# A change to a kernel

A Trainium2 kernel in raw Bass. Each change is traced through the code before it is run; then its result is given, and at the end why.

## The inputs

From the reference program:

~~~python
D_MODEL = 1024
BATCH = 1
SEQ = 1024
DEPTH = 1
DEC_BATCH = 8
DEC_SEQ = 1
PAST_LEN = 2048
PAGE_SIZE = 128
NSA_HEADS = 8
NSA_KV_HEADS = 2
NSA_GROUP = NSA_HEADS // NSA_KV_HEADS
HEAD_DIM = 64
ROPE_DIM = HEAD_DIM // 4
ROPE_THETA = 500000.0
CMP_BLOCK = 32
CMP_STRIDE = 16
SEL_BLOCK = 64
SEL_TOPN = 16
WINDOW = 512
Q_BLOCK = 128
FORCE_BONUS = 1000.0
N_NSA_ROWS = 4
DN_HEADS = 4
DN_HEAD_DIM = 128
DN_WIDTH = DN_HEADS * DN_HEAD_DIM
DN_CONV = 4
DN_CHUNK = 64
N_GROUPS = 4
EXPERTS_PER_GROUP = 8
N_EXPERTS = N_GROUPS * EXPERTS_PER_GROUP
TOP_K = 2
D_EXPERT = 512
MOE_BLOCK = 128
EPS = 1e-6
NSA_Q_COLS = NSA_HEADS * HEAD_DIM
NSA_KV_COLS = NSA_KV_HEADS * HEAD_DIM
SPLIT_SIZES = (NSA_Q_COLS,) + (NSA_KV_COLS,) * 6 + (NSA_HEADS * 3, 3 * DN_WIDTH, DN_HEADS, DN_HEADS, DN_WIDTH, D_MODEL, D_MODEL)
IN_COLS = sum(SPLIT_SIZES)
kernel_name = 'hybrid_nsa_gdn_hmoe_step'
~~~

The reference program's inputs, by name, type and shape:

~~~text
x_prompt: float32 [1, 1024, 1024]
x_sample: float32 [8, 1, 1024]
cache_nsa: float32 [1, 160, 128, 4, 2, 64]
page_table: int32 [8, 16]
state_win: float32 [1, 8, 512, 2, 2, 64]
state_dn_conv: float32 [1, 8, 3, 1536]
state_dn_S: float32 [1, 8, 4, 128, 128]
norm_mix: float32 [1, 1024]
w_in: float32 [1, 1024, 5408]
q_norm: float32 [1, 64]
k_norm: float32 [1, 3, 64]
cmp_pos: float32 [1, 2, 32, 64]
w_cmp: float32 [1, 2, 32, 64, 64]
dn_conv_w: float32 [1, 4, 1536]
dn_A_log: float32 [1, 4]
dn_dt_bias: float32 [1, 4]
dn_norm: float32 [1, 128]
w_proj_a: float32 [1, 512, 1024]
w_proj_b: float32 [1, 512, 1024]
w_out: float32 [1, 1024, 1024]
norm_ffn: float32 [1, 1024]
w_router_g: float32 [1, 1024, 4]
b_router_g: float32 [1, 4]
w_router_e: float32 [1, 1024, 32]
b_router_e: float32 [1, 32]
w_gate: float32 [1, 32, 1024, 512]
w_up: float32 [1, 32, 1024, 512]
w_down: float32 [1, 32, 512, 1024]
~~~

## The kernel

This version passes the check below. Parts that the changes do not touch are left out, as marked.

~~~python
from contextlib import ExitStack
import numpy as np
import concourse.bass as bass
from concourse import mybir
F32 = mybir.dt.float32
I32 = mybir.dt.int32
ALU = mybir.AluOpType
ACT = mybir.ActivationFunctionType
AX = mybir.AxisListType
P = 128
D = 1024
KD = D // P
# ... lines 13 to 15 left out
NT = TP // P
# ... lines 17 to 28 left out
NCP = 63
# ... lines 30 to 33 left out
Q0, KC0, VC0, KS0, VS0, KW0, VW0, NG0 = 0, 512, 640, 768, 896, 1024, 1152, 1280
# ... lines 35 to 37 left out
    cols, where, at = [], {}, 0
    def put(name, a):
        nonlocal at
        full = np.zeros((P, int(np.prod(a.shape[1:]))), np.float32)
        full[:a.shape[0]] = a.reshape(a.shape[0], -1)
        cols.append(full)
        where[name] = (at, full.shape[1])
        at += full.shape[1]
# ... lines 46 to 81 left out
    return np.concatenate(cols, axis=1).astype(np.float32), where
# ... lines 83 to 88 left out
    def at(self, name, offset, shape, dt=F32):
        self.n += 1
        return self.nc.alloc_sbuf_tensor_at(f"{name}_{self.n}", shape, dt, offset=offset)
# ... lines 92 to 105 left out
        self.L, self.start, self.end = L, start, end
# ... lines 107 to 120 left out
A_FREE = A_OA + DH * TT * 4
# ... lines 122 to 127 left out
A_SMALL = A_END - 4096
# ... lines 129 to 131 left out
        sem = L.signals.named("")
        x_loaded = [sem(f"n_x_loaded{i}") for i in range(3)]
        gain_loaded, squares_done, rs_ready, xn_ready, tp_done, ht_done, dve_step = map(
            sem, ("n_gain_loaded", "n_squares_done", "n_rs_ready", "n_xn_ready", "n_tp_done", "n_ht_done", "n_dve_step"))
# ... lines 136 to 141 left out
        rows = [P] * NT + [TS]
        block = ctx.enter_context(nc.Block())
        @block.sync
        def _(sp):
            sp.dma_start(g[:, :], gain.rearrange("(k p) -> p k", p=P), allow_slow_non_contiguous=True).then_inc(gain_loaded, 16)
            for t, n in enumerate(rows):
                if t >= 3:
                    sp.wait_ge(xn_ready, t - 2)
                src = x_p[0, t * P:(t + 1) * P, :] if t < NT else x_s[:, 0, :]
                sp.dma_start(x[0:n, t % 3, :], src).then_inc(x_loaded[t % 3], 16)
        @block.scalar
        def _(act):
            for t, n in enumerate(rows):
                act.wait_ge(x_loaded[t % 3], 16 * (t // 3 + 1))
                if t >= 1:
                    act.wait_ge(squares_done, t)
                nc.scalar.activation(junk[0:n, :], x[0:n, t % 3, :], ACT.Square, accum_out=ss[0:n, t:t + 1]).then_inc(squares_done, 1)
        @block.gpsimd
        def _(pool):
            for t, n in enumerate(rows):
                pool.wait_ge(squares_done, t + 1)
                pool.tensor_scalar(ss[0:n, t:t + 1], ss[0:n, t:t + 1], 1.0 / D, EPS, ALU.mult, ALU.add).then_inc(dve_step, 1)
                pool.wait_ge(dve_step, t + 1)
                pool.tensor_tensor(rs[0:n, t:t + 1], ss[0:n, t:t + 1], C["mhalf"][0:n, 0:1], ALU.pow).then_inc(rs_ready, 1)
# ... lines 166 to 197 left out
        sem = L.signals.named("")
# ... lines 199 to 205 left out
        units = []
        for c, (pieces, at) in enumerate(loads):
# ... lines 208 to 220 left out
        counts, done = [], [0, 0]
        for c, (pieces, _) in enumerate(loads):
# ... lines 223 to 227 left out
        block = ctx.enter_context(nc.Block())
# ... lines 229 to 254 left out
        def _(act):
            for i, (c, rows, n, m, t, dst) in enumerate(units):
                if i % 2 == 0:
                    act.wait_ge(mm_done, i + 1)
                    nc.scalar.copy(dst, source(i, c, rows, n)).then_inc(act_copied, 1)
        @block.vector
        def _(dve):
            for i, (c, rows, n, m, t, dst) in enumerate(units):
                if i % 2 == 1:
                    dve.wait_ge(mm_done, i + 1)
                    nc.vector.tensor_copy(dst, source(i, c, rows, n)).then_inc(dve_copied, 1)
class Steps:
    def __init__(self, engine, semaphore):
        self.engine, self.semaphore, self.n = engine, semaphore, 0
    def __call__(self, ins):
        self.n += 1
        ins.then_inc(self.semaphore, 1)
        self.engine.wait_ge(self.semaphore, self.n)
def block_conv(nc, L, PS, C, state_conv, conv_w, dnT, convT, out_conv_p, out_conv_s):
    NC = 12
    NR = 4 + 3 * TS
    ctx = ExitStack()
    with ctx:
        sem = L.signals.named("")
        rows_loaded, rows_tp, rows_copied, tail_tp, tail_copied, stored, conv_done, silu_done, sq_done, sum_done, sum_copied, root_done, diag_done, bcast_done, unit_done, dve_step = map(
            sem, ("c_rows_loaded", "c_rows_tp", "c_rows_copied", "c_tail_tp", "c_tail_copied", "c_stored", "c_conv_done",
                  "c_silu_done", "c_sq_done", "c_sum_done", "c_sum_copied", "c_root_done", "c_diag_done", "c_bcast_done", "c_unit_done", "c_dve_step"))
        rows = L.at("conv_rows", A_OB, [NR, NC * P])
# ... lines 283 to 288 left out
        units = [(c, j, t0, n) for c in range(8) for j, (t0, n) in enumerate(((0, 512), (512, 512), (TP, TS)))]
        block = ctx.enter_context(nc.Block())
# ... lines 291 to 303 left out
                ins = nc.tensor.transpose(PS[0][:, c * NR:(c + 1) * NR], rows[0:NR, c * P:(c + 1) * P], C["ident"][0:NR, 0:NR])
            ins.then_inc(rows_tp, 1)
            for c in range(NC):
                ins = nc.tensor.transpose(PS[1 + c // 4][0:3 + TS, (c % 4) * P:(c % 4 + 1) * P], dnT[:, c, TP - 3:TT], C["ident"][:, :])
# ... lines 308 to 372 left out
                    ins = nc.gpsimd.tensor_tensor(diag[:, u % 2], C["ident"].unsqueeze(1).to_broadcast([P, 4, P]),
                                                  rn[:, 32 * j + c:32 * j + 32:8].unsqueeze(2).to_broadcast([P, 4, P]), ALU.mult)
                else:
                    ins = nc.gpsimd.tensor_tensor(diag[0:TS, u % 2, 0, 0:TS], C["ident"][0:TS, 0:TS],
                                                  rn[0:TS, 64 + c:65 + c].to_broadcast([TS, TS]), ALU.mult)
                ins.then_inc(diag_done, 1)
        @block.scalar
        def _(act):
            act.wait_ge(tail_tp, 1)
            for c in range(NC):
                act.wait_ge(conv_done, c + 1)
                nc.scalar.activation(dnT[:, c, :], acc[:, c % 2, :], ACT.Silu).then_inc(silu_done, 1)
# ... lines 385 to 387 left out
        sem = L.signals.named("")
        loaded, dve_step, act_step = map(sem, ("d_loaded", "d_dve_step", "d_act_step"))
# ... lines 390 to 392 left out
        block = ctx.enter_context(nc.Block())
        cases = ((P, NT, R[:, :, RAB:RAB + 4], R[:, :, RAB + 4:RZ], ab_p), (TS, 1, Rs[:, RAB:RAB + 4].unsqueeze(1), Rs[:, RAB + 4:RZ].unsqueeze(1), ab_s))
        @block.sync
        def _(sp):
            sp.dma_start(par[:, 0:4], A_log.unsqueeze(0).to_broadcast([P, 4])).then_inc(loaded, 16)
            sp.dma_start(par[:, 4:8], dt_bias.unsqueeze(0).to_broadcast([P, 4])).then_inc(loaded, 16)
# ... lines 399 to 426 left out
        sem = L.signals.named("g_")
        gates_done, rows_tp, grow_done, kk_done, qk_done = map(sem, ("gates", "rows_tp", "grow", "kk", "qk"))
        w_done, w_copied, z_done, tu_done, mask_done, first_mask, t_init = map(sem, ("w", "w_copied", "z", "tu", "mask", "first_mask", "t_init"))
        first_tp, wT_done, wT_copied, vnew_done, vnew_copied, o_done, qs_scaled, s_done, s_ready = map(
            sem, ("first_tp", "wT", "wT_copied", "vnew", "vnew_copied", "o", "qs_scaled", "s", "s_ready"))
        d_in, d_exp, a_ready, qkd_ready, kv_ready, o_ready, dve_step, col_done, s_stored, small_ready = map(
            sem, ("d_in", "d_exp", "a_ready", "qkd_ready", "kv_ready", "o_ready", "dve_step", "col", "s_stored", "small"))
        t, u = Region(L, A_OA, A_END - 512), Region(L, A_OB, A_R)
        H4 = [P, DH, P]
        tg, D1, D2, Tm, Wb, wT, vnew, S, o, Bf = (t(n, H4) for n in ("tg", "D1", "D2", "T", "W", "wT", "vnew", "S", "o", "B_first"))
# ... lines 437 to 447 left out
        block = ctx.enter_context(nc.Block())
        bc = lambda m: m.unsqueeze(1).to_broadcast(H4)
        col = lambda m: m.unsqueeze(2).to_broadcast(H4)
# ... lines 451 to 464 left out
                    nc.tensor.transpose(PS[0][:, hs[h]], dnT[:, 4 + h, tok(c)], C["ident"])
                for h in heads:
                    ins = nc.tensor.transpose(PS[1][:, hs[h]], dnT[:, 8 + h, tok(c)], C["ident"])
# ... lines 468 to 481 left out
                    ins = nc.tensor.transpose(PS[3][:, hs[h]], Bf[:, h, :], C["ident"])
# ... lines 483 to 559 left out
                nc.gpsimd.tensor_tensor(Tm[:, :, :], bc(C["ident"]), Bf[:, :, :], ALU.subtract).then_inc(t_init, 1)
# ... lines 561 to 602 left out
                nc.vector.scalar_tensor_tensor(Um[i][:, :, :], v4(PS[3]), -1.0, bc(C["ident"]), ALU.mult, ALU.add).then_inc(tu_done, 1)
# ... lines 604 to 680 left out
        def _(sp):
            sp.wait_ge(s_ready, NT + 1)
            sp.dma_start(S_out.rearrange("h d e -> d h e"), S[:, :, :]).then_inc(s_stored, 16)
            sp.wait_ge(s_stored, 16)
def block_delta_sample(nc, L, PS, C, state_S, dnT, ab_s, Os, S_out):
    ctx = ExitStack()
    with ctx:
        sem = L.signals.named("e_")
        S_loaded = sem("S_loaded")
        S_stored = [sem("S_stored0"), sem("S_stored1")]
        diag_done, row_done, row_ready, kS_done, v_ready, vdiag_done, vb_done, T1_done, S_ready, o_done, o_copied, otp_done, dve_step = map(
# ... lines 692 to 705 left out
        block = ctx.enter_context(nc.Block())
# ... lines 707 to 718 left out
                nc.gpsimd.tensor_tensor(rdiag[:, i], C["ident"][0:TS, 0:TS].unsqueeze(1).to_broadcast([TS, DH, TS]),
                                        ab_s[0:TS, 0, 4 * i:4 * i + 4].unsqueeze(2).to_broadcast([TS, DH, TS]), ALU.mult).then_inc(diag_done, 1)
# ... lines 721 to 724 left out
                nc.gpsimd.tensor_tensor(diag[:, b % 2], C["ident"].unsqueeze(1).to_broadcast([P, DH, P]),
                                        vn[:, :, b].unsqueeze(2).to_broadcast([P, DH, P]), ALU.mult).then_inc(vdiag_done, 1)
# ... lines 727 to 750 left out
                ins = nc.tensor.transpose(PS[4][0:TS, h * P:(h + 1) * P], oT[:, h, :], C["ident"])
            ins.then_inc(otp_done, 1)
        @block.scalar
        def _(act):
            act.wait_ge(row_done, 1)
            nc.scalar.activation(row[:, 0], PS[3][:, 0:32].rearrange("p (h b) -> p h b", h=DH), ACT.Exp).then_inc(row_ready, 1)
            nc.scalar.copy(row[:, 1], PS[3][:, 32:64].rearrange("p (h b) -> p h b", h=DH)).then_inc(row_ready, 1)
# ... lines 758 to 781 left out
def block_delta_gate(nc, L, PS, C, dnT, Os, R, Rs, dn_norm, obT):
    ctx = ExitStack()
    with ctx:
        sem = L.signals.named("h_")
        loaded, silu_done, zg_done, sq_done, ss_done, mean_done, r_done, y_done, tp_done, copied, dve_step = map(
# ... lines 787 to 793 left out
        tiles = [(c, P, dnT[:, 8:12, c * P:(c + 1) * P], R[:, c, RZ:RW].rearrange("p (h n) -> p h n", h=DH)) for c in range(NT)]
        tiles.append((NT, TS, Os[:, :].rearrange("p (h n) -> p h n", h=DH), Rs[:, RZ:RW].rearrange("p (h n) -> p h n", h=DH)))
        block = ctx.enter_context(nc.Block())
        @block.sync
        def _(sp):
            sp.dma_start(gain[:, :], dn_norm.unsqueeze(0).to_broadcast([P, P])).then_inc(loaded, 16)
        @block.scalar
        def _(act):
            for c, n, o, z in tiles:
                nc.scalar.activation(z, z, ACT.Silu).then_inc(silu_done, 1)
            for c, n, o, z in tiles:
                act.wait_ge(tp_done, c + 1)
                nc.scalar.copy(obT[:, :, c * P:c * P + n], PS[c % 2][:, :].rearrange("p (h n) -> p h n", h=DH)[:, :, 0:n]).then_inc(copied, 1)
# ... lines 807 to 842 left out
                    ins = nc.tensor.transpose(PS[c % 2][:, h * P:h * P + n], y[0:n, c % 2, h, :], C["ident"][0:n, 0:n])
                ins.then_inc(tp_done, 1)
GROUPS = ((Q0, 8, 0), (KS0, 2, 8), (KW0, 2, 10))
def block_qk(nc, L, PS, C, q_norm, k_norm, state_win, R, Rs, gates_p, gates_s, qT, kT, kv_p, kv_s, win_p, win_s):
    ctx = ExitStack()
    with ctx:
        sem = L.signals.named("q_")
        loaded, sq_done, ss_done, mean_done, r_done, gain_ready, x_done, xg_done, rope_done, tp_done, act_copied, dve_copied, stored, passed, dve_step = map(
            sem, ("loaded", "sq", "ss", "mean", "r", "gain", "x", "xg", "rope", "tp", "act_copied", "dve_copied", "stored", "passed", "dve_step"))
        T = Region(L, A_MID, A_OA)
# ... lines 853 to 855 left out
        T = Region(L, A_FREE, A_SMALL)
# ... lines 857 to 860 left out
        block = ctx.enter_context(nc.Block())
# ... lines 862 to 934 left out
                    ins = nc.tensor.transpose(PS[2 * (c % 2)][:, j * P:j * P + n], pair, C["ident"][0:n, 0:n])
# ... lines 936 to 939 left out
                    ins = nc.tensor.transpose(PS[2 * (c % 2) + 1][:, j * P:j * P + n], x[:, at:at + P], C["ident"][0:n, 0:n])
                ins.then_inc(tp_done, 1)
        @block.scalar
        def _(act):
            nc.scalar.activation(gates_p[:, :, :], R[:, :, NG0:RAB], ACT.Sigmoid)
            nc.scalar.activation(gates_s[:, :], Rs[:, NG0:RAB], ACT.Sigmoid)
            for c, n, x in cases:
                act.wait_ge(tp_done, 2 * c + 1)
                nc.scalar.copy(qT[:, :, c * P:c * P + n], PS[2 * (c % 2)][:, :].rearrange("p (j n) -> p j n", j=4)[:, :, 0:n]).then_inc(act_copied, 1)
# ... lines 949 to 954 left out
def block_compress_prompt(nc, L, PS, C, cmp_pos, w_cmp, kT, cpos, kv_cmp):
    ctx = ExitStack()
    with ctx:
# ... lines 958 to 961 left out
        W = L.at("m_w", A_OA, [P, 2, 8, 2, 64])
        T = Region(L, A_FREE, A_SMALL)
        pos = T("m_pos", [32, P])
        posT = T("m_posT", [P, 32])
        X = T("m_X", [P, 2, 2, 64])
# ... lines 967 to 969 left out
        def _(sp):
            sp.dma_start(pos[:, :], cmp_pos.rearrange("i (q t) d -> (i q) (t d)", t=2)).then_inc(pos_loaded, 16)
            for i in range(2):
                for g in range(2):
                    for a in range(2):
                        sp.dma_start(Wg[64 * g:64 * g + 64, i, :, a, :], w_cmp[i, 16 * a:16 * a + 16].rearrange("l d e -> d l e")).then_inc(w_loaded, 16)
        @block.scalar
        def _(act):
            load_pair_weights(nc, act, w_cmp, W, pair_loaded)
            act.wait_ge(half_done, 1)
            v = PS[8].rearrange("p (b n) -> p b n", b=8)[:, 2:4, 0:128].rearrange("p g (i n) -> p g i n", i=2)
            nc.scalar.copy(X[64:P, :, :, 0:NCP], v[64:P, :, :, 1:NCP + 1]).then_inc(x_copied, 1)
        @block.tensor
        def _(pe):
            pe.wait_ge(pos_loaded, 16)
            nc.tensor.transpose(PS[0][:, 0:32], pos[:, :], C["ident"][0:32, 0:32]).then_inc(pos_tp, 1)
            pe.wait_ge(w_loaded, 128)
            for i in range(2):
                for l in range(16):
                    for g in range(2):
                        rows = slice(64 * g, 64 * g + 64)
                        ins = nc.tensor.matmul(PS[2 + g][:, 64 * i:64 * i + 64], Wg[rows, i, l, :, :].rearrange("p a e -> p (a e)"),
                                               kT[rows, 2 + i, l:l + 16 * NCP + 1:16], start=(l == 0), stop=(l == 15))
# ... lines 993 to 1002 left out
            for i in range(2):
                for g in range(2):
                    ins = nc.tensor.matmul(PS[4][0:NCP, P * i + 64 * g:P * i + 64 * g + 64], X[:, g, i, 0:NCP], twin[:, :], start=True, stop=True)
            ins.then_inc(kv_done, 1)
        @block.vector
        def _(dve):
            nc.vector.tensor_tensor(twin[:, :], C["ident"][:, 0:64], C["ident"][:, 64:P], ALU.add).then_inc(twin_ready, 1)
# ... lines 1010 to 1013 left out
            nc.vector.tensor_copy(X[0:64, :, :, 0:NCP], v[0:64, :, :, 0:NCP]).then_inc(x_copied, 1)
# ... lines 1015 to 1020 left out
            for i in range(2):
                nc.vector.tensor_tensor(kv_cmp[0:NCP, i, :], PS[4][0:NCP, P * i:P * i + P], cpos[0:NCP, i, :], ALU.add)
def block_cmp_norm(nc, L, PS, C, k_gain, n, B, kc, kcT, base, end, bank=0):
    ctx = ExitStack()
    with ctx:
        sem = L.signals.named(f"r{B}_")
        loaded, mean_done, r_done, k_ready, tp_done, copied, dve_step = map(sem, ("loaded", "mean", "r", "k_ready", "tp", "copied", "dve_step"))
        T = Region(L, base, end)
        gain = T("r_gain", [P, HD])
        sq = T("r_sq", [P, 2 * B, HD])
        mean, r = T("r_mean", [P, 2 * B]), T("r_r", [P, 2 * B])
        rot = [T(f"r_rot{i}", [P, 2 * B, ROT]) for i in range(4)]
# ... lines 1033 to 1035 left out
        def _(sp):
            sp.dma_start(gain[:, :], k_gain.unsqueeze(0).to_broadcast([P, HD])).then_inc(loaded, 16)
        @block.gpsimd
        def _(pool):
            pool.wait_ge(mean_done, 1)
            nc.gpsimd.tensor_tensor(r[0:n, :], mean[0:n, :], C["mhalf"][0:n, 0:1].to_broadcast([n, 2 * B]), ALU.pow).then_inc(r_done, 1)
        @block.vector
        def _(dve):
            step = Steps(dve, dve_step)
            step(nc.vector.tensor_tensor(sq[0:n], x, x, ALU.mult))
            step(nc.vector.tensor_reduce(mean[0:n, :], sq[0:n], AX.X, ALU.add))
# ... lines 1047 to 1056 left out
            nc.vector.tensor_tensor(rc, b, cos, ALU.mult)
            step(nc.vector.tensor_tensor(rd, a, sin, ALU.mult))
            nc.vector.tensor_tensor(a, ra, rb, ALU.subtract)
            nc.vector.tensor_tensor(b, rc, rd, ALU.add).then_inc(k_ready, 1)
            for s in range(B):
                dve.wait_ge(tp_done, s + 1)
                nc.vector.tensor_copy(kcT[:, s, 0:n], PS[bank + s % 2][:, 0:n]).then_inc(copied, 1)
        @block.tensor
        def _(pe):
            pe.wait_ge(k_ready, 1)
            for s in range(B):
                if s >= 2:
                    pe.wait_ge(copied, s - 1)
                nc.tensor.transpose(PS[bank + s % 2][:, 0:n], kc[:, s, :], C["ident"][0:n, 0:n]).then_inc(tp_done, 1)
def block_attend_prompt(nc, L, PS, C, qT, kT, kcT, kv_cmp, R, gates, oaT):
    NWT = WIN // P
    SEL, WINB, CMP, PW = 0, TP, TP + (NWT + 1) * P, TP + (NWT + 1) * P + 64
# ... lines 1074 to 1231 stand in the diff
        sem = L.signals.named("w_")
        zeroed, qbd_ready, loaded, other_loaded, tp_done, act_copied, dve_copied, s_done, new_done = map(
            sem, ("zeroed", "qbd", "loaded", "other_loaded", "tp", "act_copied", "dve_copied", "s", "new"))
        kw = L.at("w_k", A_R, [P, TS, WIN // P, P])
        kwT = L.at("w_kT", A_R + 16384, [P, TS, WIN])
        block = ctx.enter_context(nc.Block())
        @block.sync
        def _(sp):
            for b in range(TS):
                sp.dma_start(kw[:, b], state_win[b, :, 0:P].rearrange("(t p) c -> p t c", p=P)).then_inc(loaded, 16)
            sp.dma_start(pages[:, :], page_table.rearrange("(a b) n -> a (b n)", a=1)).then_inc(other_loaded, 16)
            sp.dma_start(g64[:, :], gates_s[:, :].rearrange("b (h i) -> b h i", i=3)).then_inc(other_loaded, 16)
            sp.wait_ge(other_loaded, 32)
        @block.gpsimd
        def _(pool):
            nc.gpsimd.memset(qbd[:, :, :], 0.0).then_inc(zeroed, 1)
            pool.wait_ge(zeroed, 1)
            for b in range(TS):
                nc.gpsimd.tensor_copy(qbd[0:64, b, 8 * b:8 * b + 4], qT[0:64, :, TP + b])
                ins = nc.gpsimd.tensor_copy(qbd[64:P, b, 8 * b + 4:8 * b + 8], qT[64:P, :, TP + b])
            ins.then_inc(qbd_ready, 1)
        @block.tensor
        def _(pe):
            pe.wait_ge(loaded, 16 * TS)
            for b in range(TS):
                if b >= 4:
                    pe.wait_ge((act_copied, dve_copied)[b % 2], (b - 4) // 2 + 1)
                for t in range(WIN // P):
                    ins = nc.tensor.transpose(PS[b % 4][:, t * P:(t + 1) * P], kw[:, b, t, :], C["ident"])
                ins.then_inc(tp_done, 1)
            pe.wait_ge(qbd_ready, 1)
            for b in range(TS):
                nc.tensor.matmul(PS[5][0:64, 0:2], qbd[:, b, :], kT[:, 0:2, TP + b], start=(b == 0), stop=(b == TS - 1))
# ... lines 1265 to 1267 left out
            ins.then_inc(s_done, 1)
        @block.scalar
        def _(act):
            for b in range(0, TS, 2):
                act.wait_ge(tp_done, b + 1)
                nc.scalar.copy(kwT[:, b, :], PS[b % 4]).then_inc(act_copied, 1)
        @block.vector
        def _(dve):
            for b in range(1, TS, 2):
                dve.wait_ge(tp_done, b + 1)
                nc.vector.tensor_copy(kwT[:, b, :], PS[b % 4]).then_inc(dve_copied, 1)
            dve.wait_ge(s_done, 1)
# ... lines 1280 to 1283 left out
def block_cache_keys(nc, L, PS, C, cache, pages, w_cmp, cpos, qbd, kcs, vcs):
    HP = NPAGE // 2
    ctx = ExitStack()
    with ctx:
        sem = L.signals.named("k_")
        loaded = [sem(f"loaded{i}") for i in range(3)]
        twin_ready, w_loaded, tp_done, act_copied, dve_copied, half_done, x_act, x_dve, s_done, kv_done, c_copied = map(
            sem, ("twin", "w_loaded", "tp", "act_copied", "dve_copied", "half", "x_act", "x_dve", "s", "kv", "c_copied"))
        X_ = Region(L, A_R, A_RS)
        W = X_("k_w", [P, 2, 8, 2, 64])
        T2 = [X_(f"k_T2{i}", [P, 2, 2, 8, P]) for i in range(2)]
        T3 = [X_(f"k_T3{i}", [P, PAST]) for i in range(2)]
        stage = [L.at(f"k_stage{i}", A_DN + 12288 * i, [P, HP, 3, P]) for i in range(3)]
        Y = Region(L, A_DN + 36864, A_OA - 2080)
        X = Y("k_X", [P, 4, P])
# ... lines 1299 to 1302 left out
        def copies(engine, parity, done):
            def copy(b, n):
                half, q = n // 6, n % 6
                engine.wait_ge(tp_done, QS * b + n + 1)
                src = PS[4 + n % 2]
                put = nc.scalar.copy if parity == 0 else nc.vector.tensor_copy
                at = 1024 * half + 512 * (q % 2)
                if b >= 2:
                    engine.wait_ge(half_done if q < 4 else s_done, b - 1)
                if q < 4:
                    s = src.rearrange("p (h q t) -> p t q h", q=8, t=2)
                    for g in range(2):
                        for t in range(2):
                            ins = put(T2[b % 2][64 * t:64 * t + 64, q // 2, g, :, at // 16:at // 16 + 32], s[64 * g:64 * g + 64, t])
                else:
                    ins = put(T3[b % 2][:, at:at + 512], src)
                ins.then_inc(done, 1)
            def halves(b):
                engine.wait_ge(half_done, b + 1)
                if b:
                    engine.wait_ge(kv_done, b)
                v = PS[6].rearrange("p (c n) -> p c n", c=4)
                if parity == 0:
                    nc.scalar.copy(X[64:P, :, 0:NCS], v[64:P, :, 1:NCS + 1]).then_inc(x_act, 1)
                else:
                    nc.vector.tensor_copy(X[0:64, :, 0:NCS], v[0:64, :, 0:NCS]).then_inc(x_dve, 1)
            def sums(b):
                engine.wait_ge(kv_done, b + 1)
# ... lines 1331 to 1341 left out
        def _(act):
            load_pair_weights(nc, act, w_cmp, W, w_loaded)
            copies(act, 0, act_copied)
        @block.sync
        def _(sp):
            for s, (b, half) in enumerate(steps):
                if s >= 3:
                    sp.wait_ge(tp_done, 6 * (s - 2))
# ... lines 1350 to 1353 left out
        def _(pe):
            def turn(b, n):
# ... lines 1356 to 1380 left out
            def scores(b, c):
                ins = nc.tensor.matmul(PS[c][0:64, :], qbd[:, b, :], T3[b % 2][:, 512 * c:512 * c + 512], start=(b == 0), stop=(b == TS - 1))
                if c == 3:
                    ins.then_inc(s_done, 1)
# ... lines 1385 to 1406 left out
        def _(dve):
            nc.vector.tensor_tensor(twin[:, :], C["ident"][:, 0:64], C["ident"][:, 64:P], ALU.add).then_inc(twin_ready, 1)
            copies(dve, 1, dve_copied)
def block_attend_sample(nc, L, PS, C, cache, pages, state_win, kcsT, vcs, qbd, snew, g64, sw, Rs, oaT):
    ctx = ExitStack()
    with ctx:
        sem = L.signals.named("b_")
        v_loaded, pool_v_loaded, vw_loaded = sem("v_loaded"), sem("pool_v_loaded"), sem("vw_loaded")
        c_done, grouped, g_copied, imp_done, ct_done, ct_copied, pd_done, pd_copied, pt_done, act_pt, dve_pt, o_done = map(
            sem, ("c", "grouped", "g_copied", "imp", "ct", "ct_copied", "pd", "pd_copied", "pt", "act_pt", "dve_pt", "o"))
        max_done, exp_done, p_ready, pg_ready, dve_step, pd_ready, o_copied, otp_done = map(
            sem, ("max", "exp", "p_ready", "pg_ready", "dve_step", "pd_ready", "o_copied", "otp"))
        X = Region(L, A_R, A_RS)
        v_lo = X("b_vlo", [P, 4, NPAGE, P])
        ss = X("b_ss", [64, PAST + 1])
        PT = X("b_PT", [P, NPAGE, 64])
        wT = X("b_wT", [P, WIN // P, 64])
        pc, pcg, pgT, pcT = X("b_pc", [64, P]), X("b_pcg", [64, P]), X("b_pgT", [P, 64]), X("b_pcT", [P, 64])
        score, top, msk = X("b_score", [64, 3, 40]), X("b_top", [64, 2, 8]), X("b_msk", [64, 40])
# ... lines 1426 to 1438 left out
        def _(sp):
            for b in range(4):
                load_values(sp, b, v_loaded)
            for b in range(TS):
                dst = vw_lo[:, b] if b < TS - 1 else vw_hi[:, 0]
                sp.dma_start(dst, state_win[b, :, P:2 * P].rearrange("(t p) c -> p t c", p=P)).then_inc(vw_loaded, 16)
        @block.gpsimd
        def _(pool):
            for b in (4, 5):
                load_values(pool, b, pool_v_loaded)
        @block.tensor
        def _(pe):
# ... lines 1451 to 1476 left out
            for b in range(TS):
                cols = slice(8 * b, 8 * b + 8)
# ... lines 1479 to 1553 left out
def block_merge(nc, L, PS, C, w_in, w_a, w_b, hT, oaT, obT, mixed):
    ctx = ExitStack()
    with ctx:
# ... lines 1557 to 1561 left out
        T = Region(L, A_R + 32768, A_R + 41856)
# ... lines 1563 to 1565 left out
        units = [(m, t0, n) for m in range(KD) for t0, n in THIRDS]
# ... lines 1567 to 1605 left out
        def _(dve):
            for u, (m, t0, n) in enumerate(units):
                for i in range(2):
                    dve.wait_ge(sig_done, 2 * u + i + 1)
                    nc.vector.tensor_tensor(sg[u % 2][:, i, 0:n], sg[u % 2][:, i, 0:n], PS[4 * (u % 2) + 2 + i][:, 0:n], ALU.mult).then_inc(t_done, 1)
        @block.gpsimd
        def _(pool):
            for u, (m, t0, n) in enumerate(units):
                pool.wait_ge(t_done, 2 * u + 2)
                nc.gpsimd.tensor_tensor(mixed[m][:, t0:t0 + n], sg[u % 2][:, 0, 0:n], sg[u % 2][:, 1, 0:n], ALU.add).then_inc(m_done, 1)
def block_out(nc, L, PS, C, x_p, x_s, w_out, norm_ffn, w_rg, w_re, b_rg, b_re, mixed, x1, h2_rows, logits):
    ctx = ExitStack()
    with ctx:
        sem = L.signals.named("o_")
        w_loaded, small_loaded, zeroed, zero_stored, mm_done, x1_done, sq_done, mean_done, r_done, xn_done, h2_done, tp_done, h2T_done, lg_done, lg_copied, bias_done = map(
# ... lines 1621 to 1624 left out
        Y = Region(L, A_DN, A_OA)
# ... lines 1626 to 1737 left out
def expert_weights(L, w_gate, w_up, w_down):
    sem = L.signals.named("f_")
    gu_loaded, d_loaded = ([sem(n + str(i)) for i in range(2)] for n in ("gu_loaded", "d_loaded"))
    W = [L.at(f"f_W{i}", A_W + 49152 * i, [P, 3 * 4096]) for i in range(2)]
# ... lines 1742 to 1750 left out
def block_route(nc, L, PS, C, logits, slot, weight, blocks, table, weights):
# ... lines 1752 to 1754 left out
    with ctx:
# ... lines 1756 to 1759 left out
        Y = Region(L, A_W + 49152, A_OA)
# ... lines 1761 to 1841 left out
        def _(sp):
            sp.wait_ge(blocks_ready, 1)
            e = sp.value_load(blocks[0:1, 0:1], min_val=0, max_val=NE - 1)
            load_gate_and_up(sp, 0, e)
            load_down(sp, 0, e)
        @block.scalar
        def _(act):
            act.wait_ge(exp_in, 1)
            nc.scalar.activation(ga[:, :, :], ga[:, :, :], ACT.Exp).then_inc(exp_done, 1)
            act.wait_ge(exp_in, 2)
            nc.scalar.activation(ex[:, :, :], ex[:, :, :], ACT.Exp).then_inc(exp_done, 1)
        @block.tensor
        def _(pe):
            pe.wait_ge(a_ready, 1)
            cols = lambda x: x.rearrange("p t e -> p (t e)")
            nc.tensor.matmul(PS[0][:, 0:NE * NT1], C["strictT"], cols(A[:, :, :]), start=True, stop=False)
            nc.tensor.matmul(PS[0][:, 0:NE * NT1], C["ones"], cols(before[:, 0:NT1, :]), start=False, stop=True)
            nc.tensor.matmul(PS[1][:, 0:NE], C["ones"], before[:, NT1, :], start=True, stop=True).then_inc(rank_done, 1)
# ... lines 1860 to 2040 left out
        def _(act):
            for t, n in tiles:
                if t >= 3:
                    act.wait_ge(y_done, t - 2)
                act.dma_start(r[t % 3][0:n, :, :], rows[t * P:t * P + n]).then_inc(got[t % 3], 16)
# ... lines 2046 to 2061 left out
def load_constants(nc, L, table):
    t = L.at("constants", A_CONST, [P, CONST.shape[1]])
    with nc.semaphore("constants_loaded") as loaded, nc.Block() as block:
        @block.sync
        def _(sp):
            sp.dma_start(t[:, :], table).then_inc(loaded, 16)
            sp.wait_ge(loaded, 16)
    return {name: t[:, a:a + n] for name, (a, n) in WHERE.items()}
def build(nc, I, O):
# ... lines 2071 to 2117 left out
    K = Region(L, A_OB, A_R)
# ... lines 2119 to 2148 left out
~~~

## The check

Each version is built for the chip and then run in the instruction-level simulator with its race detector on. The run must end, and the outputs must be finite and agree with the reference within bounds. A version can fail by a data race, a semaphore race, a deadlock, NaN or inf, wrong values, a read of memory that it has not written, or a refusal by the build. The simulator fills memory that was never written with NaN and refuses most reads of bytes that still belong to an earlier tile.

## Change 1, to the kernel above

~~~diff
--- before.py
+++ after.py
@@ -1074,158 +1074,249 @@
     ctx = ExitStack()
     with ctx:
         sem = L.signals.named("a_")
-        s_done, max_done, exp_done, scaled, tp_done, act_pt, dve_pt, pv_done, o_copied, dve_step = map(
-            sem, ("s", "max", "exp", "scaled", "tp", "act_pt", "dve_pt", "pv", "o_copied", "dve_step"))
+        s_done, max_done, exp_done, sc_ready, tp_done, act_pt, dve_pt, pv_done, fin_done, o_done, dve_step, pool_step = map(
+            sem, ("s", "max", "exp", "sc", "tp", "act_pt", "dve_pt", "pv", "fin", "o", "dve_step", "pool_step"))
         T = Region(L, A_MID - 2 * TT * 4, A_OA)
-        Pb = [T(f"a_P{i}", [P, PW]) for i in range(2)]
-        small = T("a_small", [P, 2, 16])
-        T = Region(L, A_FREE, A_SMALL)
-        PT = [T(f"a_PT{i}", [P, 14 * P]) for i in range(2)]
-        SLOT = (1, 2, 0)
-        units = [(i, g, j) for i in range(NT) for g in range(2) for j in range(4)]
-        def parts(i):
-            lo = max(0, i - NWT)
-            return lo, ((SEL, (i + 1) * P), (WINB, (i + 1 - lo) * P), (CMP, NCP))
-        def blocks(i):
-            lo, _ = parts(i)
-            return ([(SEL + k * P, P, 0, k) for k in range(i + 1)] + [(WINB + (k - lo) * P, P, 1, k) for k in range(lo, i + 1)]
-                    + [(CMP, NCP, 2, 0)])
+        T2 = Region(L, A_FREE, A_SMALL)
+        Pb = [T("a_P0", [P, 2, PW]), T2("a_P1", [P, 2, PW])]
+        PT = [T(f"a_PT{n}", [P, 4 * P])[:, :] for n in range(5)] + [R[:, t, 0:4 * P] for t in (4, 5, 6)]
+        RING = len(PT)
+        Bt = [R[:, t, 0:3 * P] for t in (0, 1)]
+        part_o = [R[:, t, 0:3 * P] for t in (2, 3)]
+        nmax, total, scale = (T2("a_" + n, [P, 2, 10]) for n in ("nmax", "total", "scale"))
+        S = [PS[8][:, 1024 * n:1024 * n + 1024].rearrange("p (g n) -> p g n", g=2) for n in range(2)]
+        units = [(i, j) for i in reversed(range(NT)) for j in range(4)]
+        NU = len(units)
+        def window(i):
+            return max(0, i - NWT)
+        def pieces(i):
+            segments = []
+            for branch, first in ((1, 0), (2, window(i))):
+                segments.append([[(branch, a, k, min(4, i + 1 - k), 0)] for a, k in enumerate(range(first, i + 1, 4))])
+            used = segments[1][-1][0][3] * P
+            if used + NCP <= 512:
+                segments[1][-1].append((0, 0, 0, 0, used))
+            else:
+                segments[1].append([(0, 0, 0, 0, 0)])
+            return segments
+        def width(part):
+            return part[3] * P if part[0] else NCP
+        def stat(branch, a):
+            return 2 * branch if a == 0 else 4 + 2 * branch
+        def at(i, branch, k):
+            return (CMP, SEL + k * P, WINB + (k - window(i)) * P)[branch]
         def quads(i):
-            b = blocks(i)
-            return [b[k:k + 4] for k in range(0, len(b), 4)]
-        S = PS[8]
-        sview = {0: lambda n: S[:, 0:n], 1: lambda n: S[:, 1024:1024 + n], 2: lambda n: S[:, 1024 + 640:1024 + 640 + n]}
-        first_quad = []
-        n = 0
-        for i, g, j in units:
-            first_quad.append(n)
-            n += len(quads(i))
+            sel = [(1, g, SEL + k * P, P, k) for k in range(i + 1) for g in range(2)]
+            rest = [(2, g, at(i, 2, k), P, k) for k in range(window(i), i + 1) for g in range(2)]
+            rest += [(0, g, CMP, NCP, 0) for g in range(2)]
+            a, b = ([x[n:n + 4] for n in range(0, len(x), 4)] for x in (sel, rest))
+            return [a, b + [None]]
+        stream = []
+        for u, (i, j) in enumerate(units):
+            for k in range(2):
+                for n, q in enumerate(quads(i)[k]):
+                    stream.append((u, k, n, q))
+        first_of = {}
+        for f, (u, k, n, q) in enumerate(stream):
+            first_of.setdefault((u, k), f)
+        on_act = [n == 0 and q is not None for u, k, n, q in stream]
+        real = [sum(1 for s in stream[:f] if s[3] is not None) for f in range(len(stream) + 1)]
+        copied = [sum(1 for a in on_act[:f + 1] if a == on_act[f]) for f in range(len(stream))]
+        last_of_unit = {u: max(f for f, s in enumerate(stream) if s[0] == u) for u in range(NU)}
+        piece_base = [0]
+        for i, j in units:
+            piece_base.append(piece_base[-1] + sum(len(s) for s in pieces(i)))
+        in_segment = lambda u, k: [f for f, s in enumerate(stream) if s[0] == u and s[1] == k]
         block = ctx.enter_context(nc.Block())
         @block.tensor
         def _(pe):
-            def scores(u):
-                i, g, j = units[u]
-                if u:
-                    pe.wait_ge(exp_done, u)
-                rows = slice(64 * g, 64 * g + 64)
-                q = qT[rows, j, i * P:(i + 1) * P]
-                lo, _ = parts(i)
-                for branch, first, last in ((0, 0, i), (1, lo, i)):
-                    width = (last + 1 - first) * P
-                    for c0 in range(0, width, 512):
-                        w = min(512, width - c0)
-                        out = sview[branch](width)[:, c0:c0 + w]
+            def score(u, k):
+                i, j = units[u]
+                seg = pieces(i)
+                n = piece_base[u] + k * len(seg[0])
+                for piece in seg[k]:
+                    s = S[n % 2]
+                    if n >= 2:
+                        pe.wait_ge(exp_done, n - 1)
+                    for part in piece:
+                        branch, a, k0, tiles, col = part
+                        w = width(part)
                         masks = []
-                        if c0 + w == width:
-                            masks.append((w - P, "causal"))
-                        if branch == 1 and i - first == NWT and c0 == 0:
-                            masks.append((0, "edge"))
-                        nc.tensor.matmul(out, q, kT[rows, branch, first * P + c0:first * P + c0 + w], start=True, stop=not masks)
-                        for m, (at, name) in enumerate(masks):
-                            nc.tensor.matmul(out[:, at:at + P], C["ident"], C[name], start=False, stop=(m == len(masks) - 1))
-                nc.tensor.matmul(sview[2](NCP), q, kcT[rows, 0, 0:NCP], start=True, stop=False)
-                nc.tensor.matmul(sview[2](NCP), C["ident"], C["cmpmask"][:, 64 * i:64 * i + NCP], start=False, stop=True).then_inc(s_done, 1)
-            def values(u):
-                i, g, j = units[u]
-                pe.wait_ge(scaled, u + 1)
-                f = first_quad[u]
-                for n, quad in enumerate(quads(i)):
-                    if f + n >= 2:
-                        m = f + n - 2
-                        pe.wait_ge((act_pt, dve_pt)[m % 2], m // 2 + 1)
-                    for k, (at, keys, _, _) in enumerate(quad):
-                        ins = nc.tensor.transpose(PS[4 + (f + n) % 2][0:keys, k * P:(k + 1) * P], Pb[u % 2][:, at:at + keys], C["ident"])
-                    ins.then_inc(tp_done, 1)
-                out = PS[6 + (u // 4) % 2]
-                if j == 0 and u >= 8:
-                    pe.wait_ge(o_copied, u // 4 - 1)
-                b = blocks(i)
-                for n, quad in enumerate(quads(i)):
-                    pe.wait_ge((act_pt, dve_pt)[(f + n) % 2], (f + n) // 2 + 1)
-                    for k, (at, keys, branch, kt) in enumerate(quad):
-                        v = kv_cmp[0:NCP, 1, :] if branch == 2 else R[:, kt, (VS0, VW0)[branch]:(VS0, VW0)[branch] + P]
-                        x = 4 * n + k
-                        ins = nc.tensor.matmul(out[:, j * P:(j + 1) * P], v, PT[u % 2][0:keys, x * P:(x + 1) * P], start=(x == 0), stop=(x == len(b) - 1))
+                        if branch == 0:
+                            masks.append((col, NCP, C["cmpmask"][:, 64 * i:64 * i + NCP]))
+                        else:
+                            if k0 + tiles == i + 1:
+                                masks.append((col + w - P, P, C["causal"]))
+                            if branch == 2 and k0 + NWT == i:
+                                masks.append((col, P, C["edge"]))
+                        for g in range(2):
+                            rows = slice(64 * g, 64 * g + 64)
+                            key = kT[rows, branch - 1, k0 * P:k0 * P + w] if branch else kcT[rows, 0, 0:NCP]
+                            ins = nc.tensor.matmul(s[:, g, col:col + w], qT[rows, j, i * P:(i + 1) * P], key, start=True, stop=not masks)
+                        for g in range(2):
+                            for m, (c, cols, mask) in enumerate(masks):
+                                ins = nc.tensor.matmul(s[:, g, c:c + cols], C["ident"], mask, start=False, stop=(m == len(masks) - 1))
+                    ins.then_inc(s_done, 1)
+                    n += 1
+            def turn(f):
+                u, k, n, quad = stream[f]
+                i, j = units[u]
+                if f >= 2:
+                    pe.wait_ge(act_pt if on_act[f - 2] else dve_pt, copied[f - 2])
+                bank = PS[4 + f % 2]
+                if quad is None:
+                    pe.wait_ge(sc_ready, u + 1)
+                    for b in range(3):
+                        for g in range(2):
+                            ins = nc.tensor.matmul(bank[64 * g:64 * g + 64, b * P:(b + 1) * P], scale[:, u % 2, 2 * b + g:2 * b + g + 1].to_broadcast([P, 64]),
+                                                   C["ident"], start=True, stop=True)
+                else:
+                    pe.wait_ge(exp_done, piece_base[u] + len(pieces(i)[0]) if k == 0 else piece_base[u + 1])
+                    for x, (branch, g, at, keys, kt) in enumerate(quad):
+                        ins = nc.tensor.transpose(bank[0:keys, x * P:(x + 1) * P], Pb[u % 2][:, g, at:at + keys], C["ident"])
+                ins.then_inc(tp_done, 1)
+            def weigh(f):
+                if f < 0 or stream[f][3] is None:
+                    return
+                u, k, n, quad = stream[f]
+                i, j = units[u]
+                if k == 0 and n == 0 and u >= 2:
+                    pe.wait_ge(fin_done, u - 1)
+                pe.wait_ge(act_pt if on_act[f] else dve_pt, copied[f])
+                for x, (branch, g, at, keys, kt) in enumerate(quad):
+                    if branch == 0:
+                        v, first, last = kv_cmp[0:NCP, 1, 64 * g:64 * g + 64], True, True
+                    else:
+                        c = (VS0, VW0)[branch - 1] + 64 * g
+                        v, first, last = R[:, kt, c:c + 64], kt == (0, window(i))[branch - 1], kt == i
+                    ins = nc.tensor.matmul(PS[6 + u % 2][64 * g:64 * g + 64, branch * P:(branch + 1) * P], v,
+                                           PT[real[f] % RING][0:keys, x * P:(x + 1) * P], start=first, stop=last)
                 ins.then_inc(pv_done, 1)
-            scores(0)
-            for u in range(len(units)):
-                if u + 1 < len(units):
-                    scores(u + 1)
-                values(u)
-        def copy_quad(engine, u, n, quad, done):
-            engine.wait_ge(tp_done, first_quad[u] + n + 1)
-            if n <= 1 and u >= 2:
-                engine.wait_ge(pv_done, u - 1)
-            src = PS[4 + (first_quad[u] + n) % 2]
-            full = len([b for b in quad if b[1] == P])
-            ins = None
-            pieces = []
-            if full:
-                pieces.append((P, 0, full))
-            if full < len(quad):
-                pieces.append((NCP, full, full + 1))
-            for rows, a, b in pieces:
-                dst, s = PT[u % 2][0:rows, (4 * n + a) * P:(4 * n + b) * P], src[0:rows, a * P:b * P]
-                ins = nc.scalar.copy(dst, s) if done is act_pt else nc.vector.tensor_copy(dst, s)
+            score(0, 0)
+            score(0, 1)
+            for u in range(NU):
+                for k in range(2):
+                    for n, f in enumerate(in_segment(u, k)):
+                        turn(f)
+                        if n == 0 and u + 1 < NU:
+                            score(u + 1, k)
+                        weigh(f - 2)
+            weigh(len(stream) - 2)
+            weigh(len(stream) - 1)
+        def copy_quad(engine, f):
+            u, k, n, quad = stream[f]
+            engine.wait_ge(tp_done, f + 1)
+            src = PS[4 + f % 2]
+            done = act_pt if on_act[f] else dve_pt
+            put = nc.scalar.copy if on_act[f] else nc.vector.tensor_copy
+            if quad is None:
+                if u >= 2:
+                    engine.wait_ge(fin_done, u - 1)
+                put(Bt[u % 2], src[:, 0:3 * P]).then_inc(done, 1)
+                return
+            if real[f] >= RING:
+                engine.wait_ge(pv_done, real[f] - RING + 1)
+            full = len([b for b in quad if b[3] == P])
+            for rows, a, b in ((P, 0, full), (NCP, full, len(quad))):
+                if b > a:
+                    ins = put(PT[real[f] % RING][0:rows, a * P:b * P], src[0:rows, a * P:b * P])
             ins.then_inc(done, 1)
         @block.vector
         def _(dve):
-            def maxima(u):
-                i, g, j = units[u]
-                dve.wait_ge(s_done, u + 1)
+            step = Steps(dve, dve_step)
+            def maxima(u, k):
+                i, j = units[u]
+                seg = pieces(i)
+                n = piece_base[u] + k * len(seg[0])
+                stats = nmax[:, u % 2]
+                for piece in seg[k]:
+                    dve.wait_ge(s_done, n + 1)
+                    for part in piece:
+                        branch, a, k0, tiles, col = part
+                        c = stat(branch, a)
+                        ins = nc.vector.tensor_reduce(stats[:, c:c + 2], S[n % 2][:, :, col:col + width(part)], AX.X, ALU.max, negate=True)
+                        if a:
+                            step(ins)
+                            c0 = stat(branch, 0)
+                            ins = nc.vector.tensor_tensor(stats[:, c0:c0 + 2], stats[:, c0:c0 + 2], stats[:, c:c + 2], ALU.min)
+                        if branch == 0 or a or i < 4:
+                            ins.then_inc(max_done, 1)
+                    n += 1
+            def scales(u):
+                i, j = units[u]
+                dve.wait_ge(exp_done, piece_base[u + 1])
                 if u >= 2:
-                    dve.wait_ge(exp_done, u - 1)
-                for b, (at, n) in enumerate(parts(i)[1]):
-                    ins = nc.vector.tensor_reduce(small[:, u % 2, SLOT[b]:SLOT[b] + 1], sview[b](n), AX.X, ALU.max, negate=True)
-                ins.then_inc(max_done, 1)
-            def scale(u):
-                i, g, j = units[u]
-                dve.wait_ge(exp_done, u + 1)
-                s = small[:, u % 2, :]
-                step(nc.vector.reciprocal(s[:, 8:11], s[:, 4:7]))
+                    dve.wait_ge(tp_done, last_of_unit[u - 2] + 1)
+                t, s = total[:, u % 2], scale[:, u % 2]
+                if i >= 4:
+                    step(nc.vector.tensor_tensor(t[:, 2:6], t[:, 2:6], t[:, 6:10], ALU.add))
+                step(nc.vector.reciprocal(s[:, 0:6], t[:, 0:6]))
                 if i == 0:
-                    step(nc.vector.tensor_scalar(s[:, 8:9], s[:, 8:9], C["cmpvalid"], None, ALU.mult))
-                step(nc.vector.tensor_tensor(s[:, 12:15], s[:, 8:11], gates[:, i, 3 * (4 * g + j):3 * (4 * g + j) + 3], ALU.mult))
-                for b, (at, n) in enumerate(parts(i)[1]):
-                    p = Pb[u % 2][:, at:at + n]
-                    ins = nc.vector.tensor_scalar(p, p, s[:, 12 + SLOT[b]:13 + SLOT[b]], None, ALU.mult)
-                ins.then_inc(scaled, 1)
-            def output(u):
-                i, g, j = units[u]
-                dve.wait_ge(pv_done, u + 1)
-                rows = slice(64 * g, 64 * g + 64)
-                nc.vector.tensor_copy(oaT[rows, :, i * P:(i + 1) * P], PS[6 + (u // 4) % 2][rows, :].rearrange("p (j n) -> p j n", j=4)).then_inc(o_copied, 1)
-            step = Steps(dve, dve_step)
-            maxima(0)
-            scale(0)
-            for u in range(len(units)):
-                for n, quad in enumerate(quads(units[u][0])):
-                    if (first_quad[u] + n) % 2:
-                        copy_quad(dve, u, n, quad, dve_pt)
-                if u + 1 < len(units):
-                    maxima(u + 1)
-                    scale(u + 1)
-                if u % 4 == 3:
-                    output(u)
+                    step(nc.vector.tensor_scalar(s[:, 0:2], s[:, 0:2], C["cmpvalid"], None, ALU.mult))
+                gate = gates[:, i, :].rearrange("p (g c) -> p c g", g=2)[:, 3 * j:3 * j + 3, :]
+                sv = s[:, 0:6].rearrange("p (b g) -> p b g", g=2)
+                nc.vector.tensor_tensor(sv, sv, gate, ALU.mult).then_inc(sc_ready, 1)
+            def finish(u):
+                f = last_of_unit[u]
+                dve.wait_ge(pv_done, real[f + 1])
+                dve.wait_ge(dve_pt, copied[f])
+                if u >= 2:
+                    dve.wait_ge(o_done, u - 1)
+                nc.vector.tensor_tensor(part_o[u % 2], PS[6 + u % 2][:, 0:3 * P], Bt[u % 2], ALU.mult).then_inc(fin_done, 1)
+            maxima(0, 0)
+            maxima(0, 1)
+            for u in range(NU):
+                for k in range(2):
+                    if u + 1 < NU:
+                        maxima(u + 1, k)
+                    for f in in_segment(u, k):
+                        if not on_act[f]:
+                            copy_quad(dve, f)
+                    if k == 0:
+                        scales(u)
+                        if u:
+                            finish(u - 1)
+            finish(NU - 1)
+        @block.gpsimd
+        def _(pool):
+            for u, (i, j) in enumerate(units):
+                pool.wait_ge(fin_done, u + 1)
+                o, t = oaT[:, j, i * P:(i + 1) * P], part_o[u % 2]
+                nc.gpsimd.tensor_tensor(o, t[:, 0:P], t[:, P:2 * P], ALU.add).then_inc(pool_step, 1)
+                pool.wait_ge(pool_step, u + 1)
+                nc.gpsimd.tensor_tensor(o, o, t[:, 2 * P:3 * P], ALU.add).then_inc(o_done, 1)
         @block.scalar
         def _(act):
-            def exps(u):
-                i, g, j = units[u]
-                act.wait_ge(max_done, u + 1)
+            def exps(u, k):
+                i, j = units[u]
+                seg = pieces(i)
+                n = piece_base[u] + k * len(seg[0])
                 if u >= 2:
-                    act.wait_ge(scaled, u - 1)
-                    act.wait_ge(tp_done, first_quad[u - 1])
-                s = small[:, u % 2, :]
-                for b, (at, n) in enumerate(parts(i)[1]):
-                    ins = nc.scalar.activation(Pb[u % 2][:, at:at + n], sview[b](n), ACT.Exp, bias=s[:, SLOT[b]:SLOT[b] + 1], accum_out=s[:, 4 + SLOT[b]:5 + SLOT[b]])
-                ins.then_inc(exp_done, 1)
-            exps(0)
-            for u in range(len(units)):
-                for n, quad in enumerate(quads(units[u][0])):
-                    if (first_quad[u] + n) % 2 == 0:
-                        copy_quad(act, u, n, quad, act_pt)
-                if u + 1 < len(units):
-                    exps(u + 1)
+                    act.wait_ge(tp_done, last_of_unit[u - 2] + 1)
+                    act.wait_ge(sc_ready, u - 1)
+                seen = 0
+                for piece in seg[k]:
+                    job = 3 * u + max((3, 1, 2)[part[0]] for part in piece)
+                    if job > seen:
+                        act.wait_ge(max_done, job)
+                        seen = job
+                    for part in piece:
+                        branch, a, k0, tiles, col = part
+                        c0, c, w, o = stat(branch, 0), stat(branch, a), width(part), at(i, branch, k0)
+                        for g in range(2):
+                            ins = nc.scalar.activation(Pb[u % 2][:, g, o:o + w], S[n % 2][:, g, col:col + w], ACT.Exp,
+                                                       bias=nmax[:, u % 2, c0 + g:c0 + g + 1], accum_out=total[:, u % 2, c + g:c + g + 1])
+                    ins.then_inc(exp_done, 1)
+                    n += 1
+            exps(0, 0)
+            exps(0, 1)
+            for u in range(NU):
+                for k in range(2):
+                    for f in in_segment(u, k):
+                        if on_act[f]:
+                            copy_quad(act, f)
+                    if u + 1 < NU:
+                        exps(u + 1, k)
 def block_window_keys(nc, L, PS, C, state_win, page_table, qT, kT, gates_s, qbd, snew, g64, pages, sw):
     ctx = ExitStack()
     with ctx:
~~~

### Trace

1. The diff, hunk by hunk.
 - Semaphores: `scaled` and `o_copied` go; `sc_ready`, `fin_done`, `o_done`, `pool_step` come.
 - Buffers: `Pb` becomes two `[P, 2, PW]` tiles, one in T and one in T2. `PT` becomes 8 slots, five in T and three in `R[:, 4..6, 0:512]`. `Bt` and `part_o` use `R[:, 0..3, 0:384]`. `nmax`, `total`, `scale` are new.
 - PSUM: `S` is two halves of the first 2048 columns of `PS[8]`, each with a 512-column row per g. PS[4], PS[5] take transposes; PS[6], PS[7] take outputs per unit.
 - Units: 32 pairs (i, j), i from 7 down, both g at once.
 - PE: `score`, `turn`, `weigh`. DVE: `maxima`, `scales`, `finish`, copies. Pool: two adds. ACT: `exps` and copies.

2. Space. CMP = 1024 + 640 = 1664 and PW = 1728, so one `Pb` is 13824 B. T2 holds 13824 + 3*96 = 14112 B, against 14336 B before, so it fits. T holds 13824 + 5*2048 = 24064 B, against 13952 B before. A_MID is left out, so this total has no printed limit. If qT and kT (2*16512 B) and a 49536 B dnT share one start, T has 24768 B, but that is inference. It stays a residual risk.

3. Do the R borrowings hit live data? V is read at VS0 = 896 and VW0 = 1152 with width 128. The slots end at column 512 = KC0. Only raw Q columns are overwritten, and scores read `qT`. The three groups use t = 0,1 / 2,3 / 4,5,6, so they are disjoint from each other.

4. `pieces`. i=7: sel (k0 0, 4 tiles), (4, 4); window from 3: (3, 4), (7, 1), used = 128, cmp at column 128. i=3: sel one piece; window 4 tiles, used = 512, so cmp gets its own piece. i=0: sel one; window plus cmp at 128. The counts per unit are 4, 3 and 2. `stat` gives 0, 2, 4 and for a=1 gives 6, 8, all inside 10 columns.

5. `max_done`. At i=7 the increments come from sel a=1, window a=1 and cmp: three. At i=3 and i=0, `i < 4` lets sel and window count, plus cmp: three. ACT's `job = 3 * u + max((3, 1, 2)[part[0]] ...)` matches. Is the a=0 maximum complete before `ALU.min` reads it? It carries no increment, but the later a=1 reduce does and is awaited by `step`. The vector queue is strict FIFO, and that awaited instruction also lies between writer and reader, which the Trainium skill's VectorE page gives as removing the stale read.

6. Score halves. Piece n waits `exp_done >= n-1`, which means piece n-2 has been exponentiated, and that exp had waited for its maxima. Exp of sel a=0 needs the maximum from piece n+1; PE may write n+1 once n-1 is consumed, so no cycle forms. Window a=0 needs job 2 from the next piece, by the same argument.

7. Accumulation bits in S. `start=True` clears a whole bank in the written quadrants, by the skill's PSUM page. In a shared window/cmp piece the window matmul and its causal mask finish before the cmp start, and g=0 and g=1 occupy separate banks. The two row tiles therefore never meet in one bank.

8. Output banks. Sel g=0 writes partitions 0:64 and g=1 writes 64:128, which are different quadrants. Sel completes (kt 0..i) before window starts, and window before cmp, since `quads` lists them so and `weigh` goes in stream order. Each start clears only groups already closed. Starts are kt == 0 for sel, kt == window(i) for window, and the cmp matmul itself, once each per g.

9. Stream at i=7: sel has 16 items, 4 quads. The rest has 10 + 2 items, 3 quads, then None: 8 turns, 7 real. Unit 0: `last_of_unit` = 7 and real[8] = 7. At i=0: sel one quad, rest `[w, w, c, c]`, then None. At i=1 the rest ends with `[c, c]`, so full = 0 and only the 63-row copy is issued. `ins` is set in each case.

10. Ring and banks 4/5. Turn f waits for the copy of f-2 through `copied[f-2]`, on the engine chosen by `on_act`. Slot reuse waits `pv_done >= real[f] - 7`, which covers the quad eight back. Weighing lags by two, so this is always reachable. The tail calls `weigh(len-2)`, real, and `weigh(len-1)`, None.

11. Unit boundary and deadlock, unit u. PE: first turn, `score(u+1,0)`, `weigh` of the last real quad of u-1. DVE: `maxima(u+1,0)` needs only that score, then copies, `scales(u)`, `finish(u-1)`. Even where segment 0 has a single quad (i = 0, 1), `weigh(f-2)` at its first turn issues the last `pv_done` that finish wants. ACT's `exps(u+1,0)` waits `tp_done` for unit u-1 and `sc_ready >= u`, both issued already. The None turn waits `sc_ready >= u+1`, given by `scales(u)` before DVE enters segment 1. Each wait points backwards.

12. Slot reuse. `Pb` and `total`: ACT waits `tp_done` of u-2 and `sc_ready >= u-1`. `scale`: DVE waits `tp_done` past the None turn of u-2. `nmax`: `score(u+1,0)` waits exp_done >= piece_base[u+1]-1, beyond all pieces of u-1, as each unit has at least two. PS[6 + u%2]: `pe.wait_ge(fin_done, u - 1)`. `part_o`: `dve.wait_ge(o_done, u - 1)`. `Bt`: `fin_done >= u-1`.

13. Scale values. For i >= 4, `t[:, 2:6] += t[:, 6:10]` joins sel and window halves, all written. Exps of both halves share bias c0, so the sums agree. Gate column is 12g + 3j + b; the rearranged `[:, 3j:3j+3, :]` gives (b, g), matching sv and the old `3 * (4 * g + j)` with SLOT order cmp, sel, window. `cmpvalid` scales columns 0:2 at i = 0.

14. Broadcast turn. The stationary operand is a scale column repeated 64 times and the moving operand is identity, so out[m, n] = scale[n]: query n's factor on all 64 rows. It lands in columns b*P, matching the PV layout keys → [d, query]. The TensorE page names no bar to a zero-step stationary read.

15. Masks: causal at the last tile, edge when k0 + 4 == i, cmp at its column, for both g. These equal the old positions.

16. Legality. `finish` takes one PSUM input and one SBUF input. Pool touches only SBUF, and its second add waits `pool_step`. Reduce and exp outputs are fp32 in SBUF. `at` is shadowed only inside `turn` and `weigh`, which do not call it.

17. Weighing. No printed line breaks ordering, counts or values. The riskiest new access is PE's overwrite of an S half, closed by `pe.wait_ge(exp_done, n - 1)`. What remains is the unseen end of T, and acceptance of the broadcast operand. The forecast is that the version passes.

Verdict before the run: it passes the check (chance of passing: 84 in 100).

### Result

The version passed the check. It also gave the right result on a Trainium2 chip.

## Why change 1 passed

A near version failed with a data race:

~~~text
PsumBankConflict: PSUM bank conflict (core 0): Activation READ(psum) and the earlier DVE READ(psum) both use PSUM bank 2, partitions 0-31, and nothing orders them: the earlier instruction is DVE instruction #565 and engine Activation is only synchronized with DVE instructions through #564.
Prior Instruction I-7482 : DVE TensorReduce out=[dt.float32@a_nmax_108_4936_set:[[20, 128], [1, 2]]] in=[dt.float32@psum_set+1152:[[4096, 128], [512, 2], [1, 63]]] op=AluOpType.max axis=AxisListType.X negate=True  update:S[a_max]++1
[cut]
~~~

From that version to this one:

~~~diff
--- before.py
+++ after.py
@@ -1297,10 +1297,10 @@
                 seen = 0
                 for piece in seg[k]:
-                    for m, part in enumerate(piece):
+                    job = 3 * u + max((3, 1, 2)[part[0]] for part in piece)
+                    if job > seen:
+                        act.wait_ge(max_done, job)
+                        seen = job
+                    for part in piece:
                         branch, a, k0, tiles, col = part
-                        job = 3 * u + (3, 1, 2)[branch]
-                        if job > seen:
-                            act.wait_ge(max_done, job)
-                            seen = job
                         c0, c, w, o = stat(branch, 0), stat(branch, a), width(part), at(i, branch, k0)
                         for g in range(2):
~~~

The tightest place is the shared piece, where window scores and compressed scores sit in one PSUM bank per g. For i=7 `used` is 128, so the compressed part starts at column 128. DVE reduces the window part, then the compressed part. The rule, stated by both the PSUM skill page and the message, is that two engines may not touch one bank and quadrant unordered, even when both only read.

`job = 3 * u + max((3, 1, 2)[part[0]] for part in piece)` makes ACT wait for count 3, the compressed reduce, before any exp of that piece. The near version computed `job = 3 * u + (3, 1, 2)[branch]` inside the part loop. The window exp then waited only for count 2, while the compressed reduce could still be reading the same bank.

The message fits: DVE #565 reads 63 columns at `psum_set+1152`, which is 1024 + 128, the second half of `S` at column 128. Activation was synchronized only through #564, likely the window `ALU.min`. The Activation side is likely the window exp. Single-part pieces need no such maximum, because the reduce that may still run reads the other half.

The trace in hindsight. The forecast was right, but the deciding hazard was never asked about. Step 5 quoted the `job` line and matched its counts, treating it as data readiness for the bias. Step 7 examined the shared piece only for TensorE's start flags and row tiles. No step asked whether ACT's window exp could meet DVE's compressed reduce in one bank. Step 17 ranked PE's overwrite of an S half as riskiest, while the near run failed on the ACT and DVE reads.

Step 2 rested on the left-out end of T, and step 14 left the zero-step stationary operand open. The pass settles both for the build and the simulator, and the chip run gave the right result with that operand.

To carry over. When several score parts share a PSUM bank and one engine reduces them part by part, check that the other engine's first read of that bank waits for the last reduce on it, not just for the value it consumes. Disjoint columns and read-only access do not remove the conflict.
